# A change to a kernel

A Trainium2 kernel in raw Bass. Each change is traced through the code before it is run; then its result is given, and at the end why.

## The inputs

From the reference program:

~~~python
D_MODEL = 2048
BATCH = 1
SEQ = 512
DEPTH = 1
HEAD_DIM = 64
MIX_WIDTH = D_MODEL
NSA_HEADS = MIX_WIDTH // 2 // HEAD_DIM
NSA_KV_HEADS = NSA_HEADS // 4
NSA_GROUP = NSA_HEADS // NSA_KV_HEADS
SWA_HEADS = (MIX_WIDTH - NSA_HEADS * HEAD_DIM) // HEAD_DIM
SWA_KV_HEADS = SWA_HEADS // 8
SWA_GROUP = SWA_HEADS // SWA_KV_HEADS
CMP_LEN = 32
CMP_STRIDE = 16
CMP_HIDDEN = 4 * HEAD_DIM
SEL_BLOCK = 64
N_SEL = 16
NSA_WINDOW = 512
SWA_WINDOW = 128
NUM_BUCKETS = 32
REL_MAX_DISTANCE = 1024
N_BIAS_HEADS = NSA_HEADS + SWA_HEADS
D_FF = -(-8 * D_MODEL // (3 * 256)) * 256
QBLOCK = 128
RMS_EPS = 1e-5
NEG_INF = -1e30
FORCE_SCORE = 1e6
SPLIT_SIZES = (
    NSA_HEADS * HEAD_DIM,
    NSA_KV_HEADS * HEAD_DIM, NSA_KV_HEADS * HEAD_DIM,
    NSA_KV_HEADS * HEAD_DIM, NSA_KV_HEADS * HEAD_DIM,
    NSA_KV_HEADS * HEAD_DIM, NSA_KV_HEADS * HEAD_DIM,
    NSA_HEADS * 3,
    SWA_HEADS * HEAD_DIM,
    SWA_KV_HEADS * HEAD_DIM, SWA_KV_HEADS * HEAD_DIM,
)
def setup_inputs(seed: int = 0) -> dict:
    key = jax.random.key(seed)
    ks = jax.random.split(key, 18)
    f32 = jnp.float32
    nrm = lambda k, shape, s: jax.random.normal(k, shape, f32) * s
    return {
        "x": nrm(ks[0], (BATCH, SEQ, D_MODEL), 1.0),
        "rel_bias": nrm(ks[1], (NUM_BUCKETS, N_BIAS_HEADS), 0.5),
        "norm_mix": 1.0 + nrm(ks[2], (DEPTH, D_MODEL), 0.02),
        "norm_ffn": 1.0 + nrm(ks[3], (DEPTH, D_MODEL), 0.02),
        "w_in": nrm(ks[4], (DEPTH, D_MODEL, PROJ_WIDTH), D_MODEL ** -0.5),
        "b_in": nrm(ks[5], (DEPTH, PROJ_WIDTH), 0.02),
        "cmp_pos_k": nrm(ks[6], (DEPTH, CMP_LEN, HEAD_DIM), 0.1),
        "cmp_pos_v": nrm(ks[7], (DEPTH, CMP_LEN, HEAD_DIM), 0.1),
        "cmp_k_w1": nrm(ks[8], (DEPTH, CMP_LEN * HEAD_DIM, CMP_HIDDEN), (CMP_LEN * HEAD_DIM) ** -0.5),
        "cmp_k_w2": nrm(ks[9], (DEPTH, CMP_HIDDEN, HEAD_DIM), CMP_HIDDEN ** -0.5),
        "cmp_v_w1": nrm(ks[10], (DEPTH, CMP_LEN * HEAD_DIM, CMP_HIDDEN), (CMP_LEN * HEAD_DIM) ** -0.5),
        "cmp_v_w2": nrm(ks[11], (DEPTH, CMP_HIDDEN, HEAD_DIM), CMP_HIDDEN ** -0.5),
        "sinks": nrm(ks[12], (DEPTH, SWA_HEADS), 1.0),
        "w_out": nrm(ks[13], (DEPTH, MIX_WIDTH, D_MODEL), MIX_WIDTH ** -0.5),
        "w_gate": nrm(ks[14], (DEPTH, D_MODEL, D_FF), D_MODEL ** -0.5),
        "w_up": nrm(ks[15], (DEPTH, D_MODEL, D_FF), D_MODEL ** -0.5),
        "w_down": nrm(ks[16], (DEPTH, D_FF, D_MODEL), D_FF ** -0.5),
        "norm_final": 1.0 + nrm(ks[17], (D_MODEL,), 0.02),
    }
def setup_inputs(seed=0):
    import zlib
    import numpy as np
    out = dict(_drawn_inputs(seed))
    spreads = {}
    factors = {'norm_mix': 8.0,
     'norm_ffn': 4.053,
     'b_in': 2.941,
     'cmp_pos_k': 8.0,
     'sinks': 28.849,
     'norm_final': 8.004,
     'cmp_pos_v': 8.0}
    for name, (base, spread) in spreads.items():
        noise = np.random.default_rng([zlib.crc32(name.encode()), seed]).standard_normal(out[name].shape)
        drawn = base * np.exp(spread * noise) if base else spread * noise
        out[name] = __import__('jax').numpy.asarray(drawn.astype(out[name].dtype))
    for name, factor in factors.items():
        out[name] = (out[name] * factor).astype(out[name].dtype)
    return out
~~~

## The kernel

This version passes the check below. Parts that the changes do not touch are left out, as marked.

~~~python
import math
from contextlib import ExitStack
import numpy as np
import concourse.bass as bass
from concourse import mybir
F32 = mybir.dt.float32
F32R = mybir.dt.float32r
ALU = mybir.AluOpType
ACT = mybir.ActivationFunctionType
AX = mybir.AxisListType
P = 128
SEQ = 512
D_MODEL = 2048
HEAD_DIM = 64
NSA_HEADS = 16
NSA_KV = 4
SWA_HEADS = 16
HEADS = NSA_HEADS + SWA_HEADS
# ... lines 19 to 22 left out
NUM_BUCKETS = 32
# ... lines 24 to 28 left out
KT = D_MODEL // P
TT = SEQ // P
N_CMP = (SEQ - CMP_LEN) // CMP_STRIDE + 1
UNIT_KT = 4
UNIT_COLS = 512
UNIT = UNIT_KT * UNIT_COLS
# ... lines 35 to 49 left out
MINIS_PER_RUN = KT // MINI_KT
# ... lines 51 to 53 left out
def bucket_of_distance():
    exact = NUM_BUCKETS // 2
# ... lines 56 to 58 left out
    large = exact + (ratio * np.float32(NUM_BUCKETS - exact)).astype(np.int32)
    return np.where(d < exact, d, np.minimum(large, NUM_BUCKETS - 1))
def in_units():
    units = []
    for g, (c0, n, tile) in enumerate(IN_RUNS):
        kt = UNIT // n
        units += [(g, k, kt, c0, n, tile) for k in range(0, KT, kt)]
# ... lines 66 to 69 left out
N_OUT = KT // UNIT_KT
# ... lines 71 to 73 left out
HALF_KT = KT // 2
# ... lines 75 to 123 left out
    before = sum(16 for past in OUT_SLOTS for at in past.values() if at == slot)
# ... lines 125 to 131 left out
ROUNDS = HEADS // 4
# ... lines 133 to 200 left out
def split_steps():
    steps = []
    for t in range(KT // 2):
        after = next(x for x in OUT_AFTER if ITEMS[x][1] // 2 == t)
# ... lines 205 to 212 left out
EARLY = [(i, t) for i in EARLY_BANK for t in range(UNIT_KT)]
# ... lines 214 to 220 left out
def build(nc, x, rel_bias, norm_mix, norm_ffn, w_in, b_in, cmp_pos_k, cmp_pos_v, cmp_k_w1,
# ... lines 222 to 226 left out
    bias_dram = nc.dram_tensor("bias_scratch", [HEADS, P, BIAS_W], F32)
    with ExitStack() as ctx:
        def sb(name, shape, dt=F32):
            return ctx.enter_context(nc.sbuf_tensor(name, shape, dt))
        def sem(name):
            return ctx.enter_context(nc.semaphore(name))
        ident = sb("ident", [P, P])
# ... lines 234 to 242 left out
        with ExitStack() as front:
# ... lines 244 to 247 left out
            act_hi = first("act_hi", [P, KT, SEQ], F32R)
            act_lo = first("act_lo", [P, KT, SEQ], F32R)
# ... lines 250 to 270 left out
        banks = [ctx.enter_context(nc.psum_tensor(f"bank{i}", [P, SEQ], F32)) for i in range(8)]
        SETS = [banks[0:4], banks[4:8]]
        def tile_of(t):
            return proj_q[:, t, :] if t < K_S else proj_kv[:, t - K_S, :]
        x_chunk = [proj_kv[:, 4 * s:4 * s + 4, :] for s in range(2)]
        x_stage = [proj_kv[:, 8 + s, :] for s in range(X_RING)]
        bias_rows = prob_x[0:HEADS, :]
        rel_rows = proj_q[0:HEADS, 9, 0:NUM_BUCKETS]
        rel_t = proj_q[0:HEADS, 9, 128:128 + NUM_BUCKETS]
        vec_rows = proj_q[:, 10, 0:P]
# ... lines 281 to 290 left out
        blocks = [x_chunk[s].rearrange("p a b -> p (a b)")[:, 0:16 * ROWS_C].rearrange(
# ... lines 292 to 383 left out
        up_stage = temps[:, 1536:2048]
        h_stage = late[:, 4 * UNIT:5 * UNIT].rearrange("p (s h c) -> p s h c", s=2, h=2)
        h_last = late[:, 4 * UNIT:5 * UNIT].rearrange("p (f t a c) -> p f t a c", f=2, t=2, a=2)
        H_HOME = [("B11", 0), ("B11", 1), ("T1", 0), ("T1", 1), ("B21", 0), ("B21", 1), ("T2", 0)]
        def h_flat(r):
            return half_of(xc, H_HOME[r][0], H_HOME[r][1], PIECE_AT)
        def h_operand(r):
            return h_flat(r).rearrange("p (h k t) -> p h k t", h=2, k=4)
        def sums(name, half):
            at = PIECE_AT if name == "T2" else 0
            return half_of(x_plain, name, half, at).rearrange("p (q i c) -> p q i c", q=2, i=2)
        sum_11, sum_7, sum_3 = sums("T2", 1), sums("T3", 0), sums("T3", 1)
        sum_4, sum_u, sum_5 = sums("B22", 0), sums("B22", 1), sums("T4", 0)
        y_junk = half_of(x_plain, "T2", 0, 0)
        y_rows = [[sum_11, sum_3], [sum_4, sum_7]]
        g_final = quad(LAST_DOWN, "B22")
        last_hi = [late[:, 3 * UNIT:4 * UNIT]] + [half_of(xc, *H_HOME[r], 0) for r in (0, 2, 4)]
        last_lo = [half_of(xc, "T4", 1, 0)] + [half_of(xc, *H_HOME[r], 0) for r in (1, 3, 5)]
        b_tile = vecs[:, 0:PROJ_TILES]
        g_mix = vecs[:, 32:32 + KT]
        g_ffn = vecs[:, 32 + KT:32 + 2 * KT]
        pos = [vecs[:, 64 + CMP_LEN * s:64 + CMP_LEN * (s + 1)] for s in range(2)]
        norm_in = sem("norm_in")
        consts_in = sem("consts_in")
        rel_in = sem("rel_in")
        w2_in = sem("w2_in")
        rel_read = sem("rel_read")
        setup_pool = sem("setup_pool")
        ident_made = sem("ident_made")
        valid_made = sem("valid_made")
        ones_made = sem("ones_made")
        setup_pe = sem("setup_pe")
        vecs_ready = sem("vecs_ready")
        bias_built = sem("bias_built")
        bias_saved = sem("bias_saved")
        x_in = [sem(f"x_in{s}") for s in range(2)]
        xT_ready = sem("xT_ready")
        x_staged = sem("x_staged")
        first_in = [sem(f"first_in{t}") for t in range(UNIT_KT - 1)]
        first_hi = sem("first_hi")
        first_lo = sem("first_lo")
        xg_staged = sem("xg_staged")
        act_hi_done = sem("act_hi_done")
        act_lo_done = sem("act_lo_done")
        squared = sem("squared")
        square_added = sem("square_added")
        sum_ready = sem("sum_ready")
        mean_ready = sem("mean_ready")
        root_ready = sem("root_ready")
        raw_in = [sem(f"raw_in{s}") for s in range(RAW)]
        hi_done = sem("hi_done")
        lo_done = sem("lo_done")
        unit_done = sem("unit_done")
        bank_read = sem("bank_read")
        biased = sem("biased")
        dve_chain = sem("dve_chain")
        w1_in = [sem(f"w1_in{s}") for s in range(2)]
        gate_exp = sem("gate_exp")
        gate_made = sem("gate_made")
        prep_pe = sem("prep_pe")
        blocks_made = sem("blocks_made")
        gelu_done = sem("gelu_done")
        v_copied = sem("v_copied")
        hid_copied = sem("hid_copied")
        kc_made = sem("kc_made")
        prep_done = sem("prep_done")
        mini_in = [sem(f"mini_in{s}") for s in range(MINI_RAW)]
        mini_hi_done = sem("mini_hi_done")
        mini_lo_done = sem("mini_lo_done")
        mini_done = sem("mini_done")
        mini_read = sem("mini_read")
        mini_biased = sem("mini_biased")
        table_in = [sem(f"table_in{s}") for s in range(8)]
        stack_hi = sem("stack_hi")
        stack_lo = sem("stack_lo")
        scored = sem("scored")
        masked = sem("masked")
        exped = sem("exped")
        normed = sem("normed")
        factor_made = sem("factor_made")
        third_copied = sem("third_copied")
        first_transposed = sem("first_transposed")
        third_transposed = sem("third_transposed")
# ... lines 467 to 529 left out
        CONSTS = 13
# ... lines 531 to 560 left out
                    los.append((len(his), src, k_hi[f:f + 64, :], k_lo[d:d + 64, :], 1.0))
            return his, los
        def stack_part(r, part):
            count = len(stack_sources(r)[0])
            if part is None:
                return 0, count
            per = -(-count // STACK_PARTS)
            return per * part, min(count, per * (part + 1))
        def last_bank(i, dq):
            return banks[4 * (i % 2) + dq]
        def unit_at(step):
            if step < N_IN:
                return IN_UNITS[step][2], IN_UNITS[step][4]
            return UNIT_KT, UNIT_COLS
        def out_raw(n):
            if n == 0:
                return mini_raw[:, :, :].rearrange("p s c -> p (s c)")
            return raw[:, (OUT0 + n) % RAW, :]
        def raw_unit(slot, kt=UNIT_KT, cols=UNIT_COLS):
            return raw[:, slot, :].rearrange("p (t c) -> p t c", t=kt)
        def rows(w, r0, kt, c0, cols):
            return w[bass.ds(r0, kt * P), bass.ds(c0, cols)].rearrange("(t p) c -> p t c", p=P)
        block = ctx.enter_context(nc.Block())
        @block.sync
        def _(sp):
            def load(src, step, i=0, per=0, kt=UNIT_KT):
                slot = step % RAW
                if step >= RAW:
                    sp.wait_ge(lo_done, step - RAW + 1 + per * i)
                sp.dma_start(raw_unit(slot, kt), src).then_inc(raw_in[slot], 16)
            def load_in(step):
                _, k, kt, c0, n, _ = IN_UNITS[step]
                load(rows(w_in, P * k, kt, c0, n), step, kt=kt)
            def load_x(c):
                if c >= 2:
                    sp.wait_ge(xT_ready, 4 * (c - 1))
                sp.dma_start(x_chunk[c % 2], x[:, UNIT_COLS * c:UNIT_COLS * (c + 1)].rearrange(
                    "(i p) c -> p i c", p=P)).then_inc(x_in[c % 2], 16)
            def load_first(t):
# ... lines 600 to 607 stand in the diff
            sp.dma_start(vec_rows[48:48 + KT, :], norm_ffn[0].rearrange("(r c) -> r c", c=P))\
              .then_inc(consts_in, 16)
            for c0, n, tile in BIAS_RUNS:
                sp.dma_start(vec_rows[tile:tile + n // P, :],
                              b_in[c0:c0 + n].rearrange("(r c) -> r c", c=P)).then_inc(consts_in, 16)
            sp.dma_start(vec_rows[PROJ_TILES:32, :], b_in[0:P].rearrange("(r c) -> r c", c=P))\
              .then_inc(consts_in, 16)
            for s, p in enumerate((cmp_pos_k[0], cmp_pos_v[0])):
                for half in range(2):
                    sp.dma_start(vec_rows[64 + 32 * s:96 + 32 * s, 64 * half:64 * half + 64], p)\
                       .then_inc(consts_in, 16)
            sp.dma_start(rel_rows, rel_bias).then_inc(rel_in, 16)
            sp.dma_start(sink_sb[:, 0, :], bass.AP(sinks.tensor, sinks.offset,
                                                    [[0, P], [1, SWA_HEADS]])).then_inc(rel_in, 16)
            load_x(2)
            load_in(2)
            load_x(3)
            load_in(3)
            load_in(4)
            sp.dma_start(w1[0], cmp_k_w1[0].rearrange("(j p) m -> p j m", p=P))\
              .then_inc(w1_in[0], 16)
            load_in(5)
            load_in(6)
            sp.wait_ge(bias_built, 2)
            sp.dma_start(w1[1], cmp_v_w1[0].rearrange("(j p) m -> p j m", p=P))\
              .then_inc(w1_in[1], 16)
            load_in(7)
            for step in range(8, N_IN):
                load_in(step)
                if step == 11:
                    sp.wait_ge(prep_pe, PREP["hidden0"])
                    for half in range(2):
                        sp.dma_start(w2k[:, :, half, :], cmp_k_w2[0].rearrange(
                            "(k p) d -> p k d", p=P)).then_inc(w2_in, 16)
                    sp.dma_start(w2v, cmp_v_w2[0].rearrange("(k p) d -> p k d", p=P))\
                      .then_inc(w2_in, 16)
                if step < 16:
                    for c in (2 * COPIES * (step - 8), 2 * COPIES * (step - 8) + COPIES):
# ... lines 646 to 661 left out
            def load_out(n):
                slot = (OUT0 + n) % RAW
                dst = out_raw(n).rearrange("p (t c) -> p t c", t=UNIT_KT)
                for half in range(2):
                    sp.dma_start(dst[:, :, HALF_COLS * half:HALF_COLS * (half + 1)],
                                 rows(w_out, UNIT_COLS * n, UNIT_KT, HALF_K * half, HALF_COLS))\
# ... lines 668 to 681 left out
            for item in range(-1, N_ITEMS):
                for h in range(4, HEADS):
# ... lines 684 to 824 left out
            def load_unit(dq):
                slot = QUAD_SLOT[GROUPS][dq]
                sp.dma_start(slot_flat(slot).rearrange("p (t c) -> p t c", t=UNIT_KT),
                             rows(w_down, UNIT_COLS * LAST_BLOCK, UNIT_KT, UNIT_COLS * dq, UNIT_COLS))\
# ... lines 829 to 875 left out
        def _(pool):
            nc.gpsimd.memset(ident[:, :], 0.0).then_inc(setup_pool, 1)
            nc.gpsimd.memset(valid[:, :], 1.0).then_inc(setup_pool, 1)
            pool.wait_ge(setup_pool, 2)
            nc.gpsimd.affine_select(out=ident[:, :], in_=ident[:, :], compare_op=ALU.not_equal,
# ... lines 881 to 885 left out
            for k in range(KT):
# ... lines 887 to 925 left out
        def _(act):
# ... lines 927 to 934 left out
            def first_split_hi(t):
                act.wait_ge(first_in[t] if t < UNIT_KT - 1 else raw_in[0], 16)
                cols = slice(UNIT_COLS * t, UNIT_COLS * (t + 1))
                nc.scalar.activation(w_hi[:, 0, cols], raw[:, 0, cols], ACT.Copy)\
                  .then_inc(first_hi if t < UNIT_KT - 1 else hi_done, 1)
            def input_tile(k):
                ps = SETS[1][k % 4]
                act.wait_ge(xT_ready, k + 1)
                if k >= X_RING:
                    act.wait_ge(squared, k - X_RING + 1)
                nc.scalar.activation(act_hi[:, k, :], ps[:, :], ACT.Copy,
                                     scale=g_mix[:, k:k + 1])
                nc.scalar.activation(x_stage[k % X_RING], ps[:, :], ACT.Copy).then_inc(x_staged, 1)
# ... lines 948 to 953 left out
            def mini_bias(run):
                for t in range(2):
                    act.wait_ge(mini_read, 2 * run + t + 1)
                    tile = MINI_RUNS[run][1] + t
                    p = tile_of(tile)
                    nc.scalar.activation(p, p, ACT.Identity, bias=b_tile[:, tile:tile + 1])\
                      .then_inc(mini_biased, 1)
            def root(n):
                act.wait_ge(mean_ready, n)
                nc.scalar.activation(square[0], sumsq, ACT.Sqrt).then_inc(root_ready, 1)
            def add_bias(g):
                for t in range(IN_TILES[g]):
                    n = tiles_before(g) + t + 1
                    act.wait_ge(bank_read, n)
                    p = tile_of(IN_RUNS[g][2] + t)
                    nc.scalar.activation(p, p, ACT.Identity,
                                         bias=b_tile[:, IN_RUNS[g][2] + t:IN_RUNS[g][2] + t + 1])\
                      .then_inc(biased, 1)
            def stack_hi_of(r, part=None):
                first, last = stack_part(r, part)
                if first == 0:
                    if PLACE[r] >= 2:
                        act.wait_ge(scored, 4 * first_item(ORDER[PLACE[r] - 1]))
                    if run_of(first_queries(r)) is None:
                        act.wait_ge(biased, ALL_READ)
                    else:
                        act.wait_ge(mini_biased, 2 * run_of(first_queries(r)) + 2)
                for n in range(first, last):
                    src, dst, scale = stack_sources(r)[0][n]
                    if r == 0 and n in (3, 6):
                        mini_hi_of(MINI_RING + (n > 3))
                    nc.scalar.activation(dst, src, ACT.Copy, scale=scale).then_inc(stack_hi, 1)
            act.dma_start(vec_rows[32:32 + KT, :], norm_mix[0].rearrange("(r c) -> r c", c=P))\
               .then_inc(norm_in, 16)
            act.wait_ge(ones_made, 1)
            nc.scalar.activation(cstats[:, 0, 0:1], ones[:, 0:1], ACT.Copy)
            act.wait_ge(vecs_ready, 1)
            for c in range(4):
# ... lines 992 to 1000 stand in the diff
                if step < N_IN:
                    split_hi(step)
                if step in (8, 11):
                    s = (8, 11).index(step)
                    act.wait_ge(prep_pe, PREP[f"hidden{s}"])
                    nc.scalar.activation(hidden[s], banks[4 * s][0:ROWS_C, 0:CMP_HIDDEN],
                                         ACT.Gelu_apprx_tanh).then_inc(gelu_done, 1)
                if step - 2 in IN_LAST:
                    add_bias(IN_LAST.index(step - 2))
                if step == 15:
                    act.wait_ge(biased, tiles_before(4))
                    g_rows = tile_of(GATE)[0:N_GATES, :]
                    nc.scalar.activation(g_rows, g_rows, ACT.Exp, scale=-1.0).then_inc(gate_exp, 1)
                if step == N_IN:
                    mini_hi_of(0)
                    mini_hi_of(1)
            act.wait_ge(unit_done, N_IN - 1)
            act.wait_ge(lo_done, N_IN - 1)
            stack_hi_of(0)
            for m in minis_of(0):
                mini_hi_of(m)
            def exps(x):
                kind, h = ITEMS[x]
                if kind == "c":
                    act.wait_ge(masked, 4 * x + 4)
                    p = prob_c[:, :, h % 4:h % 4 + 2, :]
                    nc.scalar.activation(p, p, ACT.Exp).then_inc(exped, 1)
                    return
                n = HEAD_INDEX[x]
                for i in range(TT):
                    act.wait_ge(masked, 4 * x + i + 1)
                    off, keys = key_columns(kind, i)
                    p = prob[n % 3][:, off:off + P * len(keys)]
                    nc.scalar.activation(p, p, ACT.Exp, scale=-1.0, bias=stats[:, n % 4, 0, i:i + 1],
                                         accum_out=stats[:, n % 4, 1, i:i + 1]).then_inc(exped, 1)
                if kind == "b":
                    nc.scalar.activation(stats[:, n % 4, 2, :], stats[:, n % 4, 0, :], ACT.Exp,
                                         bias=sink_sb[:, 0, h - NSA_HEADS:h - NSA_HEADS + 1])\
# ... lines 1039 to 1122 left out
            for t in range(2 * UNIT_KT, 3 * UNIT_KT):
# ... lines 1124 to 1126 left out
            for t in range(3 * UNIT_KT, KT):
# ... lines 1128 to 1183 left out
            def raise_b(name):
# ... lines 1185 to 1192 left out
                for part in range(2):
                    act.wait_ge(b_raised, HALF_KT * n + 4 * part + 4)
                    cols = slice(PIECE * part, PIECE * (part + 1))
# ... lines 1196 to 1198 left out
            def t_hi_of(n):
# ... lines 1200 to 1207 left out
                for part in range(2):
                    cols = slice(PIECE * part, PIECE * (part + 1))
# ... lines 1210 to 1222 left out
            for part in range(2):
                cols = slice(PIECE * part, PIECE * (part + 1))
# ... lines 1225 to 1341 left out
        def _(dve):
# ... lines 1343 to 1347 left out
            def split_lo(step, i=0, per=0):
                kt, cols = unit_at(step)
                dve.wait_ge(hi_done, step + 1 + per * i)
                n = kt * cols
                src = out_raw(step - OUT0) if step >= OUT0 else raw[:, step % RAW, 0:n]
                nc.vector.tensor_tensor(w_lo[:, step % RING, 0:n], src,
                                        w_hi[:, step % RING, 0:n].bitcast(F32), ALU.subtract)\
                  .then_inc(lo_done, 1)
            def add_square(k, n):
                dve.wait_ge(squared, n + 1)
                sq = in_square[n % 4] if n < KT else square[n % 2]
# ... lines 1359 to 1363 left out
            def first_split_lo(t):
                if t < UNIT_KT - 1:
# ... lines 1366 to 1368 left out
                cols = slice(UNIT_COLS * t, UNIT_COLS * (t + 1))
                nc.vector.tensor_tensor(w_lo[:, 0, cols], raw[:, 0, cols],
                                        w_hi[:, 0, cols].bitcast(F32), ALU.subtract)\
                  .then_inc(first_lo if t < UNIT_KT - 1 else lo_done, 1)
            def input_tile(k):
                dve.wait_ge(x_staged, k + 1)
                nc.vector.scalar_tensor_tensor(act_lo[:, k, :], SETS[1][k % 4][:, :],
                                               g_mix[:, k:k + 1], act_hi[:, k, :].bitcast(F32),
                                               ALU.mult, ALU.subtract).then_inc(act_lo_done, 1)
# ... lines 1378 to 1381 left out
                then(nc.vector.tensor_scalar(t, t, -0.5, 1.5, ALU.mult, ALU.add))
                if made is None:
                    then(nc.vector.tensor_tensor(y, y, t, ALU.mult))
                else:
                    nc.vector.tensor_tensor(y, y, t, ALU.mult).then_inc(made, 1)
                    dve.wait_ge(made, count)
            def mean_square(bank, n):
                dve.wait_ge(sum_ready, n)
                dve.wait_ge(square_added, KT * n)
                nc.vector.tensor_scalar(sumsq, bank[:, :], 1.0 / D_MODEL, RMS_EPS, ALU.mult, ALU.add)\
                  .then_inc(mean_ready, 1)
            def rstd_of(n):
                dve.wait_ge(mean_ready, n)
                dve.wait_ge(root_ready, n)
                newton(sumsq, square[0], rstd, square[1])
            def scale_group(g):
                dve.wait_ge(unit_done, IN_LAST[g] + 1)
                if IN_RUNS[g][2] in (K_S, K_W):
                    dve.wait_ge(prep_pe, PREP["hidden0" if IN_RUNS[g][2] == K_S else "hidden1"])
                for t in range(IN_TILES[g]):
                    nc.vector.tensor_tensor(tile_of(IN_RUNS[g][2] + t), SETS[g % 2][t][:, :], rstd,
                                            ALU.mult).then_inc(bank_read, 1)
            def mini_lo_of(m):
                dve.wait_ge(mini_hi_done, m + 1)
                nc.vector.tensor_tensor(mini_lo[:, m % MINI_RING, :], mini_raw[:, m % MINI_RAW, :],
                                        mini_hi[:, m % MINI_RING, :].bitcast(F32), ALU.subtract)\
                  .then_inc(mini_lo_done, 1)
            def mini_out(run):
                dve.wait_ge(mini_done, MINIS_PER_RUN * (run + 1))
                for t in range(2):
                    nc.vector.tensor_tensor(tile_of(MINI_RUNS[run][1] + t), banks[MINI_AT[t]][:, :],
                                            rstd, ALU.mult).then_inc(mini_read, 1)
            nc.vector.memset(ones[:, :], 1.0).then_inc(ones_made, 1)
            nc.vector.memset(kc_hi[:, :, :].bitcast(F32), 0.0).then_inc(ones_made, 1)
            nc.vector.memset(kc_lo[:, :, :].bitcast(F32), 0.0).then_inc(ones_made, 1)
            dve.wait_ge(setup_pe, 1)
            nc.vector.tensor_copy(vecs[:, 32:32 + KT], banks[0][:, 0:KT]).then_inc(vecs_ready, 1)
            dve.wait_ge(vecs_ready, 1)
# ... lines 1420 to 1432 stand in the diff
            dve.wait_ge(setup_pe, 3)
# ... lines 1434 to 1440 stand in the diff
            bucket = bucket_of_distance()
            runs = []
            for b in sorted(set(bucket.tolist())):
                ds = np.flatnonzero(bucket == b)
                runs.append((b, int(ds[0]), int(ds[-1])))
            for b, d0, d1 in runs:
                n = d1 - d0 + 1
                last = nc.vector.tensor_copy(bias_rows[:, SEQ - 1 - d1:SEQ - d0],
                                             rel_t[:, b:b + 1].to_broadcast([HEADS, n]))
            last.then_inc(bias_built, 1)
            for b, d0, d1 in runs:
                d1 = min(d1, SWA_WINDOW - 1)
                if d0 <= d1:
                    n = d1 - d0 + 1
                    last = nc.vector.tensor_copy(
                        bias_rows[:, BIAS_W + SEQ - 1 - d1:BIAS_W + SEQ - d0],
                        rel_t[:, b:b + 1].to_broadcast([HEADS, n]))
            last.then_inc(bias_built, 1)
            dve.wait_ge(rel_in, 16 * 2)
            nc.vector.tensor_scalar(sink_sb[:, 1, :], sink_sb[:, 0, :], -1.0, None, ALU.mult)\
              .then_inc(ones_made, 1)
            def make_blocks(s):
                for t in range(2):
                    for half in range(2):
                        src = tile_of((K_C, V_C)[s] + t)[64 * half:64 * half + 64, :]
                        for lp in range(2):
                            for jj in range(2):
                                v = src[:, CMP_STRIDE * jj + lp:]
                                v = bass.AP(src.tensor, v.offset,
                                            [list(src.ap[0]), [2, 8], [CMP_STRIDE, N_CMP]])
                                pv = pos[s][64 * half:64 * half + 64, :]
                                pv = bass.AP(pv.tensor, pv.offset + CMP_STRIDE * jj + lp,
                                             [list(pv.ap[0]), [2, 8], [0, N_CMP]])
                                last = nc.vector.tensor_tensor(
                                    blocks[s][64 * lp:64 * lp + 64, 8 * jj:8 * jj + 8, 2 * t + half, :],
                                    v, pv, ALU.add)
                last.then_inc(blocks_made, 1)
            def prepare(step):
# ... lines 1479 to 1503 left out
                elif step == 16:
                    dve.wait_ge(prep_pe, PREP["kc"])
                    dve.wait_ge(ones_made, 4)
# ... lines 1507 to 1635 left out
            for step in range(5, N_IN + 2):
                if step < N_IN:
                    split_lo(step)
# ... lines 1639 to 1652 left out
            for x in range(N_ITEMS + 3):
# ... lines 1654 to 1665 left out
                if x == ROUND_LAST0:
                    split_lo(OUT0)
# ... lines 1668 to 1671 left out
                if x == N_ITEMS + 1:
                    split_lo(OUT0 + 1)
# ... lines 1674 to 1764 left out
            for t in range(2 * UNIT_KT, 3 * UNIT_KT):
# ... lines 1766 to 1768 left out
            split_lo(OUT0 + 2)
            for t in range(3 * UNIT_KT, KT):
# ... lines 1771 to 1775 left out
            split_lo(OUT0 + 3)
# ... lines 1777 to 1844 left out
            def x_lo_of(name, part):
                cols = slice(PIECE * part, PIECE * (part + 1))
# ... lines 1847 to 2087 left out
            for i in range(TT):
# ... lines 2089 to 2105 left out
                newton(mean, stats[:, 1, 0, i:i + 1], rows_rstd, t, out_rstd, i + 1)
                dve.wait_ge(g_final_in, 16)
                dve.wait_ge(y_made, 4 * i + 4)
                for q in range(2):
                    y = y_rows[i // 2][1][:, q, i % 2, :]
                    cols = slice(1024 * q + 512, 1024 * q + 1024)
                    last = nc.vector.scalar_tensor_tensor(y, y, rows_rstd, g_final[:, cols],
                                                          ALU.mult, ALU.mult)
                last.then_inc(out_scaled[1], 1)
        @block.tensor
        def _(pe):
            def unit(step, x_hi, x_lo, dst, first, last, i=0, per=0, kt=UNIT_KT, cols=UNIT_COLS,
                     before=None):
                if step >= 1:
                    pe.wait_ge(lo_done, step + 1 + per * i)
                wh = w_hi[:, step % RING, 0:kt * cols].rearrange("p (t c) -> p t c", t=kt)
                wl = w_lo[:, step % RING, 0:kt * cols].rearrange("p (t c) -> p t c", t=kt)
                for t in range(kt):
                    if before is not None:
                        before(t)
                    for c in range(cols // P):
                        cs = slice(P * c, P * (c + 1))
                        start, stop = first and t == 0, last and t == kt - 1
                        nc.tensor.matmul(dst[c][:, :], wh[:, t, cs], x_lo(t), start=start, stop=False)
                        nc.tensor.matmul(dst[c][:, :], wl[:, t, cs], x_hi(t), start=False, stop=False)
                        done = nc.tensor.matmul(dst[c][:, :], wh[:, t, cs], x_hi(t), start=False,
                                                stop=stop)
                done.then_inc(unit_done, 1)
            def act_unit(step, k0, dst, kt=UNIT_KT, cols=UNIT_COLS, i=0, per=0, before=None):
                unit(step, lambda t: act_hi[:, k0 + t, :], lambda t: act_lo[:, k0 + t, :], dst,
                     k0 == 0, k0 + kt == KT, i, per, kt, cols, before)
            def in_unit(step):
                g, k, kt, _, n, _ = IN_UNITS[step]
                def first_group(t):
                    if step == 0:
                        if t < kt - 1:
                            pe.wait_ge(first_lo, t + 1)
                        else:
# ... lines 2144 to 2156 stand in the diff
                        t = nc.tensor.transpose(SETS[1][k % 4][:, P * i:P * (i + 1)],
# ... lines 2158 to 2163 stand in the diff
                  .then_inc(sum_ready, 1)
            def prepare(name):
                kind, s = name.rstrip("01234"), int(name[-1]) if name[-1].isdigit() else 0
                if kind == "hidden":
                    pe.wait_ge(w1_in[s], 16)
                    pe.wait_ge(blocks_made, s + 1)
                    for j in range(16):
                        last = nc.tensor.matmul(banks[4 * s][0:ROWS_C, 0:CMP_HIDDEN],
                                                blocks[s][:, j, :, :].rearrange("p h n -> p (h n)"),
                                                w1[s][:, j, :], start=j == 0, stop=j == 15)
                elif kind == "hidT":
                    pe.wait_ge(gelu_done, s + 1)
                    for k in range(2):
                        last = nc.tensor.transpose(
                            banks[(5, 6)[s]][:, ROWS_C * k:ROWS_C * (k + 1)],
                            hidden[s][:, P * k:P * (k + 1)], ident[0:ROWS_C, 0:ROWS_C])
                elif kind == "kc":
                    pe.wait_ge(hid_copied, 1)
                    pe.wait_ge(w2_in, 16 * 3)
                    for k in range(2):
                        last = nc.tensor.matmul(banks[7][:, 0:ROWS_C],
                                                w2k[:, k, :, :].rearrange("p r d -> p (r d)"),
                                                hid_k[:, k, :], start=k == 0, stop=k == 1)
                elif kind == "gates":
                    pe.wait_ge(gate_made, 1)
                    for j in range(TT):
                        last = nc.tensor.transpose(banks[5][:, N_GATES * j:N_GATES * (j + 1)],
                                                   tile_of(GATE)[0:N_GATES, P * j:P * (j + 1)],
                                                   ident[0:N_GATES, 0:N_GATES])
                elif kind == "vc":
                    pe.wait_ge(hid_copied, 2)
                    for h in range(NSA_KV):
                        for k in range(2):
                            last = nc.tensor.matmul(banks[4][:, HEAD_DIM * h:HEAD_DIM * (h + 1)],
                                                    hid_v[:, k, h, :, :].rearrange("p r c -> p (r c)"),
                                                    w2v[:, k, :], start=k == 0, stop=k == 1)
                else:
                    _, t, bank = V_TILES[s]
                    if s == 0:
                        pe.wait_ge(biased, tiles_before(3))
                        pe.wait_ge(hid_copied, 2)
                    elif s == 1:
                        pe.wait_ge(kc_made, 1)
                    elif s == 2:
                        pe.wait_ge(kc_made, 2)
                    elif s == 3:
                        pe.wait_ge(gate_made, 2)
                    else:
                        pe.wait_ge(mini_biased, 2)
                    for j in range(TT):
                        last = nc.tensor.transpose(bank[:, P * j:P * (j + 1)],
                                                   tile_of(t)[:, P * j:P * (j + 1)], ident[:, :])
                last.then_inc(prep_pe, 1)
            pe.wait_ge(ident_made, 1)
            pe.wait_ge(norm_in, 16)
            nc.tensor.transpose(banks[0][:, 0:KT], vec_rows[32:32 + KT, :],
                                ident[32:32 + KT, 32:32 + KT]).then_inc(setup_pe, 1)
            transpose_input(0)
# ... lines 2222 to 2235 stand in the diff
            pe.wait_ge(mean_ready, 1)
            for step in range(4, N_IN):
                if step == 8:
                    pe.wait_ge(gelu_done, 1)
                if step == 12:
                    pe.wait_ge(gelu_done, 2)
                in_unit(step)
                for name in PREP_AFTER.get(step, ()):
                    pe.wait_ge(bank_read, tiles_before(IN_UNITS[step][0]))
                    prepare(name)
            def score(x):
                kind, h = ITEMS[x]
                slot = (PLACE[h // 4] + 1) % 2
                if x == first_item(h // 4):
                    pe.wait_ge(stack_lo, STACK_BEFORE[PLACE[h // 4] + 1])
                def queries(head, i):
                    at = SEQ * (head % 4) + P * i
                    return w_hi[:, slot, at:at + P]
                if kind == "c":
                    if x >= 1:
                        pe.wait_ge(masked, 4 * x)
                    for i in range(TT):
                        for e in range(2):
                            at = 64 * i + 32 * e
                            nc.tensor.matmul(banks[0][:, at:at + 32], queries(h + e, i),
                                             kc_lo[:, h // 4, :], start=True, stop=False)
                            last = nc.tensor.matmul(banks[0][:, at:at + 32], queries(h + e, i),
                                                    kc_hi[:, h // 4, :], start=False, stop=True)
                        last.then_inc(scored, 1)
                    return
                k_hi = 2 * SEQ if kind == "w" else 0
                for i in range(TT):
                    b, to = S_BANK[i]
                    if ITEMS[x - 1][0] != "c":
                        pe.wait_ge(masked, 4 * (x - 1) + max(2, i + 1))
                    elif i == TT - 1:
                        pe.wait_ge(masked, 4 * x)
                    elif x >= 2:
# ... lines 2274 to 2281 left out
            def transpose_first(x):
# ... lines 2283 to 2288 left out
                if kind == "c":
                    pe.wait_ge(normed, NORM_BEFORE[x] + 1)
                    for i in range(TT):
                        last = nc.tensor.transpose(
                            banks[T_AT[0]][:, P * i:P * (i + 1)],
                            prob_c[:, i, :, :].rearrange("p h c -> p (h c)"), ident[:, :])
# ... lines 2295 to 2298 left out
                for i in range(TT):
                    pe.wait_ge(normed, NORM_BEFORE[x] + i + 1)
                    off, keys = key_columns(kind, i)
                    for m, j in enumerate(keys):
                        b, col = where[j]
                        col += P * (i - j)
                        if b < 2:
                            last = nc.tensor.transpose(banks[T_AT[b]][:, col:col + P],
                                                       prob[n % 3][:, off + P * m:off + P * (m + 1)],
                                                       ident[:, :])
                last.then_inc(first_transposed, 1)
            def transpose_third(x):
                n = HEAD_INDEX[x]
                pe.wait_ge(copied, COPY_BEFORE[x] + 1)
                for i in (2, 3):
                    off, _ = key_columns("s", i)
                    last = nc.tensor.transpose(banks[T_AT[2]][:, P * (i - 2):P * (i - 1)],
                                               prob[n % 3][:, off + 2 * P:off + 3 * P], ident[:, :])
# ... lines 2317 to 2347 left out
            def out_tile(n, i, t):
                step, kt, toks = OUT0 + n, UNIT_KT * n + t, slice(P * i, P * (i + 1))
                wh = w_hi[:, step % RING, :].rearrange("p (t c) -> p t c", t=UNIT_KT)[:, t, :]
                wl = w_lo[:, step % RING, :].rearrange("p (t c) -> p t c", t=UNIT_KT)[:, t, :]
# ... lines 2352 to 2354 left out
                return nc.tensor.matmul(dst[:, :], act_hi[:, kt, toks], wh, start=False,
                                        stop=kt == KT - 1)
            def out_unit(n):
                pe.wait_ge(oa_lo, UNIT_KT * (n + 1))
                pe.wait_ge(lo_done, OUT0 + n + 1)
                for i in range(TT):
                    if n == 0 and i in EARLY_BANK:
                        continue
                    for t in range(UNIT_KT):
                        done = out_tile(n, i, t)
                done.then_inc(unit_done, 1)
            def early_tiles(x):
                if x == EARLY_STEP[0]:
                    pe.wait_ge(mini_read, 2 * len(MINI_RUNS))
                    pe.wait_ge(oa_lo, UNIT_KT)
# ... lines 2370 to 2413 left out
            def mini(m):
# ... lines 2415 to 2420 left out
                for t in range(MINI_KT):
                    for c in range(2):
                        cs, dst, kt = slice(P * c, P * (c + 1)), banks[MINI_AT[c]], MINI_KT * k + t
# ... lines 2424 to 2427 left out
                        done = nc.tensor.matmul(dst[:, :], wh[:, t, cs], act_hi[:, kt, :],
                                                start=False, stop=kt == KT - 1)
# ... lines 2430 to 2453 left out
            def turn(name):
# ... lines 2455 to 2461 left out
                for j in range(4):
# ... lines 2463 to 2465 left out
                    for t in (2 * j, 2 * j + 1):
                        for i in range(2):
                            at = HALF_TOK * (t % 2) + P * i
                            last = nc.tensor.transpose(
                                bank[:, at:at + P],
                                x2[:, 2 * half + i, HALF_K * kh + P * t:HALF_K * kh + P * (t + 1)],
                                ident[:, :])
                    last.then_inc(turned, 1)
            def first_piece(k, x, half, first, last):
# ... lines 2475 to 2477 left out
                for t in range(4):
                    cols = slice(PIECE * (k % 2) + HALF_TOK * t, PIECE * (k % 2) + HALF_TOK * (t + 1))
                    for a in range(2):
                        cs = slice(P * a, P * (a + 1))
# ... lines 2482 to 2516 left out
            def product(n, e, bank, start):
                x = X_OPERAND[PRODUCTS[e]]
                for part in range(2):
# ... lines 2520 to 2525 left out
                    for t in range(4):
                        cols = slice(PIECE * part + HALF_TOK * t, PIECE * part + HALF_TOK * (t + 1))
                        for a in range(2):
                            cs, dst = slice(P * a, P * (a + 1)), bank[:, HALF_TOK * a:HALF_TOK * (a + 1)]
# ... lines 2530 to 2564 left out
            def row_product(n, e, first, start):
# ... lines 2566 to 2569 left out
                for part in range(2):
# ... lines 2571 to 2574 left out
                    for t in range(2):
                        for i in range(2):
                            toks, dst = slice(P * i, P * (i + 1)), banks[first + i]
# ... lines 2578 to 2616 left out
            def last_down(i, dq):
                wh, wl = (w.rearrange("p (t c) -> p t c", t=4) for w in (last_hi[dq], last_lo[dq]))
                toks = slice(P * (i % 2), P * (i % 2 + 1))
# ... lines 2620 to 2657 left out
~~~

## The check

Each version is built for the chip and then run in the instruction-level simulator with its race detector on. The run must end, and the outputs must be finite and agree with the reference within bounds. A version can fail by a data race, a semaphore race, a deadlock, NaN or inf, wrong values, a read of memory that it has not written, or a refusal by the build. The simulator fills memory that was never written with NaN and refuses most reads of bytes that still belong to an earlier tile.

## Change 1, to the kernel above

~~~diff
--- before.py
+++ after.py
@@ -600,8 +600,14 @@
                 _, k, kt, c0, n, _ = IN_UNITS[0]
                 sp.dma_start(raw_unit(0, kt)[:, t, :], rows(w_in, P * (k + t), 1, c0, n)[:, 0, :])\
                   .then_inc(first_in[t] if t < kt - 1 else raw_in[0], 16)
-            load_x(0)
-            for t in range(UNIT_KT):
+            def load_first_x(half):
+                cols = slice(2 * P * half, 2 * P * (half + 1))
+                sp.dma_start(x_chunk[0][:, :, cols],
+                             x[:, cols].rearrange("(i p) c -> p i c", p=P)).then_inc(x_in[0], 16)
+            load_first_x(0)
+            load_first(0)
+            load_first_x(1)
+            for t in range(1, UNIT_KT):
                 load_first(t)
             load_x(1)
             load_in(1)
@@ -992,9 +998,9 @@
                 if c >= 1:
                     split_hi(c)
                 for k in range(4 * c, 4 * c + 4):
-                    input_tile(k)
                     if c == 0:
                         first_split_hi(k)
+                    input_tile(k)
             split_hi(4)
             root(1)
             for step in range(5, N_IN + 2):
@@ -1420,13 +1426,14 @@
             for k in range(KT):
                 if k >= 4 and k % 4 == 0:
                     split_lo(k // 4)
-                input_tile(k)
                 if k < 4:
                     first_split_lo(k)
+                input_tile(k)
                 if k >= 2:
                     add_square(k - 2, k - 2)
             for k in (KT - 2, KT - 1):
                 add_square(k, k)
+            split_lo(4)
             dve.wait_ge(setup_pe, 2)
             nc.vector.tensor_copy(vecs[:, 0:32], SETS[1][1][:, 0:32]).then_inc(vecs_ready, 1)
             nc.vector.tensor_copy(vecs[:, 32 + KT:P], SETS[1][1][:, 32 + KT:P]).then_inc(vecs_ready, 1)
@@ -1434,7 +1441,6 @@
             nc.vector.tensor_scalar(rel_t, SETS[1][2][0:HEADS, 0:NUM_BUCKETS], -1.0, None, ALU.mult)\
               .then_inc(rel_read, 1)
             mean_square(SETS[1][0], 1)
-            split_lo(4)
             rstd_of(1)
             dve.wait_ge(rel_read, 1)
             then(nc.vector.memset(bias_rows[:, 0:2 * BIAS_W], MASKED))
@@ -2144,13 +2150,18 @@
                             pe.wait_ge(lo_done, 1)
                     if t == 2 and step < 3:
                         transpose_input(step + 1)
+                    if t == 2 and step == 3:
+                        transpose_vectors()
+                        sum_squares(SETS[1][0], 1)
                     pe.wait_ge(act_lo_done, k + t + 1)
                 if k == 0 and g >= 2:
                     pe.wait_ge(bank_read, tiles_before(g - 1))
                 act_unit(step, k, SETS[g % 2], kt, n, before=first_group if g == 0 else None)
             def transpose_input(c):
-                pe.wait_ge(x_in[c % 2], 16 * (c // 2 + 1))
+                pe.wait_ge(x_in[c % 2], 16 * (c // 2 + 1 + (c == 2)))
                 for k in range(4 * c, 4 * c + 4):
+                    if k == 2:
+                        pe.wait_ge(x_in[0], 16 * 2)
                     if k >= 4:
                         pe.wait_ge(act_lo_done, k - 3)
                     for i in range(TT):
@@ -2158,6 +2169,14 @@
                                                 x_chunk[c % 2][:, i, P * (k % 4):P * (k % 4 + 1)],
                                                 ident[:, :])
                     t.then_inc(xT_ready, 1)
+            def transpose_vectors():
+                pe.wait_ge(act_lo_done, KT)
+                pe.wait_ge(consts_in, 16 * CONSTS)
+                nc.tensor.transpose(SETS[1][1][:, 0:P], vec_rows, ident[:, :]).then_inc(setup_pe, 1)
+                pe.wait_ge(rel_in, 16 * 2)
+                nc.tensor.transpose(SETS[1][2][0:HEADS, 0:NUM_BUCKETS], rel_rows,
+                                    ident[0:NUM_BUCKETS, 0:NUM_BUCKETS]).then_inc(setup_pe, 1)
+                pe.wait_ge(ones_made, 1)
             def sum_squares(bank, n):
                 pe.wait_ge(square_added, KT * n)
                 nc.tensor.matmul(bank[:, :], ones[:, :], sumsq, start=True, stop=True)\
@@ -2222,14 +2241,6 @@
             pe.wait_ge(vecs_ready, 1)
             for step in range(3):
                 in_unit(step)
-            pe.wait_ge(act_lo_done, KT)
-            pe.wait_ge(consts_in, 16 * CONSTS)
-            nc.tensor.transpose(SETS[1][1][:, 0:P], vec_rows, ident[:, :]).then_inc(setup_pe, 1)
-            pe.wait_ge(rel_in, 16 * 2)
-            nc.tensor.transpose(SETS[1][2][0:HEADS, 0:NUM_BUCKETS], rel_rows,
-                                ident[0:NUM_BUCKETS, 0:NUM_BUCKETS]).then_inc(setup_pe, 1)
-            pe.wait_ge(ones_made, 1)
-            sum_squares(SETS[1][0], 1)
             in_unit(3)
             pe.wait_ge(vecs_ready, 3)
             pe.wait_ge(rel_read, 1)
~~~

### Trace

1. The diff, hunk by hunk.
- Hunk 1 (sync queue): `load_x(0)` becomes two DMAs, `load_first_x(0)` and `load_first_x(1)`. Each fills 256 columns of `x_chunk[0]` and adds 16 to `x_in[0]`. `load_first(0)` is issued between them.
- Hunk 2 (ScalarE): for c = 0, `first_split_hi(k)` now precedes `input_tile(k)`. Touches `first_in`, `raw_in[0]`, `first_hi`, `hi_done`, `w_hi` slot 0.
- Hunk 3 (VectorE): `first_split_lo(k)` precedes `input_tile(k)`; `split_lo(4)` is placed before `wait_ge(setup_pe, 2)`.
- Hunk 4 (VectorE): the old `split_lo(4)` after `mean_square` is removed.
- Hunk 5 (TensorE): at step 3, t = 2, `transpose_vectors()` and `sum_squares(SETS[1][0], 1)` run; `transpose_input` waits for `16 * (c // 2 + 1 + (c == 2))` and, at k = 2, for `x_in[0]` at 32.
- Hunk 6: defines `transpose_vectors`, writing `SETS[1][1]` and `SETS[1][2]`.
- Hunk 7: removes the same block from before `in_unit(3)`.

2. The increments of `x_in[0]`. Three DMAs now add to it: `load_first_x(0)`, `load_first_x(1)` and `load_x(2)`. The total is 48. `x_in[1]` gets `load_x(1)` and `load_x(3)`, total 32. The thresholds in `transpose_input`: c = 0 gives 16·(0+1+0) = 16; c = 1 gives 16 on `x_in[1]`; c = 2 gives 16·(1+1+1) = 48; c = 3 gives 16·(1+1+0) = 32 on `x_in[1]`. The k = 2 wait asks for 32. Each threshold is reachable, so none hangs.

3. What the c = 0 wait must guarantee. For k = 0 and 1 the transposes read `x_chunk[0][:, i, 0:128]` and `[:, i, 128:256]`, the columns of `load_first_x(0)`. The only guard is `pe.wait_ge(x_in[0], 16)`. Does the value 16 mean that half 0 has landed? The sync queue issues
`load_first_x(0)`, `load_first(0)`, `load_first_x(1)`.
`load_first_x` has no wait, and the printed body of `load_first` is a `dma_start` with `then_inc`. Both halves are therefore in flight together on one semaphore.

4. The Trainium skill, "DMA: Bandwidth & Descriptors", states that each engine of a DMA adds its own +1, that only the full count means all data landed, that completion is not first-in-first-out per issuing queue, and that a wait on a semaphore shared by two DMAs in flight can pass on the later DMA's early completions. Each half spans 128 partitions and so 16 engines. A value of 16 can be 16 from half 0, or 10 from half 0 and 6 from half 1. Nothing orders the increments of half 1 after the wait for 16. The wait is met by different increments, and the transposes of k = 0 can start on bytes not yet loaded. This is a semaphore race, present in the program's structure on every schedule, and it sits at the first `transpose_input(0)`, which follows only the waits on `ident_made` and `norm_in`.

5. The other two waits on `x_in[0]`. Can `load_x(2)` contribute to the 32 at k = 2? It is issued after `sp.wait_ge(xT_ready, 4 * (c - 1))`, which is 4. `xT_ready` reaches 4 after the transposes of k = 3, which come after the k = 2 wait on TensorE. So 32 can only be both halves in full. The 48 at c = 2 is the sum of all three DMAs and is unambiguous as well. The overwrite of `x_chunk[0]` by `load_x(2)` is held by the same `xT_ready` wait.

6. ScalarE and VectorE order for k < 4. ScalarE: `first_split_hi(0)` waits on `first_in[0]` at 16 and adds to `first_hi`; `input_tile(0)` waits on `xT_ready` at 1. For k = 3 it waits on `raw_in[0]` and adds 1 to `hi_done`, still before `split_hi(1)`. These waits depend on DMAs that the sync queue issues without waits, and on TensorE's `transpose_input(0)`, which needs neither engine's split. VectorE: the waits of `first_split_lo` are left out (lines 1366 to 1368). Its increments keep their order: `first_lo` 1, 2, 3, then `lo_done` 1 before `split_lo(1)`. No cycle appears in the printed lines.

7. The moved `split_lo(4)`. It waits for `hi_done` at 5, which `split_hi(4)` gives after ScalarE's `input_tile(15)`. It now stands before the `vecs` copies, so `vecs_ready`, `rel_read` and `mean_ready` come after it. Could `split_hi(4)` wait on any of those? Its body and `RING` are left out. What TensorE needs from VectorE inside `in_unit(3)` is `ones_made` at 1, `lo_done` at 4 (`split_lo(3)`, at k = 12), `act_lo_done` at 16 and `square_added` at 16. All four are raised before `split_lo(4)` in VectorE's order, so TensorE finishes unit 3 and raises `unit_done` to 4 without it. A wait of `split_hi(4)` on `unit_done` up to 4 is then met. `root(1)` follows `split_hi(4)` and waits on `mean_ready` 1, which follows `split_lo(4)` and `sum_ready`: a chain, no loop. `lo_done` still counts 1, 2, 3, 4, 5 in order.

8. Whether the moved block runs. It needs g = 0 and t = 2 at step 3. `IN_RUNS` is left out; the first run has kt = `UNIT_KT` = 4 by `load_first` and `first_in`, so steps 0 to 3 are group 0 with k = 0, 4, 8, 12, and `first_group(2)` is called at step 3. The block runs once, and `setup_pe` reaches 2 and 3, `sum_ready` 1.

9. PSUM use of the moved block. Group 0 accumulates in `SETS[0]`, banks 0 to 3. The transposes write banks 5 and 6 and `sum_squares` writes bank 4 with `start=True`. The Trainium skill, "PSUM — Partial Sum Buffer", limits the clearing of written-bits to the bank of the output, so the open sums in banks 0 to 3 are untouched. Are banks 4 to 6 still being read? Their last readers are the `input_tile` calls for k = 12, 13, 14. VectorE's read precedes `act_lo_done`, and it waits on `x_staged` at k + 1, raised by ScalarE's second read. `pe.wait_ge(act_lo_done, KT)` opens `transpose_vectors` and covers both engines.

10. Waits removed with hunk 7: `act_lo_done` 16, `consts_in` 208, `rel_in` 32, `ones_made` 1, and `square_added` 16 inside `sum_squares`. Each reappears in hunk 6 or in the call in hunk 5. The sync queue issues the constants before `load_x(2)`, so they do not depend on step 3. Step 4 writes `SETS[1]` only after `vecs_ready` 3, `rel_read` 1 and `mean_ready` 1, which still follow `in_unit(3)`.

11. Legality of the new DMA. Destination `x_chunk[0][:, :, cols]` is [128, 4, 256]; the source `x[:, cols]` rearranged is [128, 4, 256], with contiguous runs of 1024 bytes. Shapes and dtype agree, and the two destinations are disjoint.

12. Weighing. One fault stands: `pe.wait_ge(x_in[0], 16)` at c = 0 with both `load_first_x` DMAs incrementing `x_in[0]` unordered. It is met at the very first input transpose. The same defect could show as an unordered read of `x_chunk[0]`, a data race, but that read follows the ambiguous wait. The remaining moves close on printed waits. The version should fail with a semaphore race on `x_in[0]`.

Verdict before the run: it fails with a semaphore race (chance of passing: 7 in 100).

### Result

The version failed with a semaphore race.

~~~text
SemaphoreRace: PE (I-8527) waits for semaphore $113 x_in0 >= 16, which can be met by SP (I-52) (incremented it to 16) and also by SP (I-54) (incremented it to 32): on hardware the wait may pass after either.
~~~

## Trying a fix

Steps 3 and 4 found it: I-52 and I-54 are the two `load_first_x` halves, both counted by `x_in0`, $113, at PE's wait for 16. Half 0 needs its own count. `w2_in` is idle until after `hidden0`, costs no extra semaphore, and needs its total raised.

~~~diff
--- before.py
+++ after.py
@@ -604,5 +604,6 @@
                 cols = slice(2 * P * half, 2 * P * (half + 1))
                 sp.dma_start(x_chunk[0][:, :, cols],
-                             x[:, cols].rearrange("(i p) c -> p i c", p=P)).then_inc(x_in[0], 16)
+                             x[:, cols].rearrange("(i p) c -> p i c", p=P))\
+                  .then_inc((w2_in, x_in[0])[half], 16)
             load_first_x(0)
             load_first(0)
@@ -2159,8 +2160,11 @@
                 act_unit(step, k, SETS[g % 2], kt, n, before=first_group if g == 0 else None)
             def transpose_input(c):
-                pe.wait_ge(x_in[c % 2], 16 * (c // 2 + 1 + (c == 2)))
+                if c == 0:
+                    pe.wait_ge(w2_in, 16)
+                else:
+                    pe.wait_ge(x_in[c % 2], 16 * (c // 2 + 1))
                 for k in range(4 * c, 4 * c + 4):
                     if k == 2:
-                        pe.wait_ge(x_in[0], 16 * 2)
+                        pe.wait_ge(x_in[0], 16)
                     if k >= 4:
                         pe.wait_ge(act_lo_done, k - 3)
@@ -2199,5 +2203,5 @@
                 elif kind == "kc":
                     pe.wait_ge(hid_copied, 1)
-                    pe.wait_ge(w2_in, 16 * 3)
+                    pe.wait_ge(w2_in, 16 * 4)
                     for k in range(2):
                         last = nc.tensor.matmul(banks[7][:, 0:ROWS_C],
~~~

Half 0 alone can give `w2_in` 16, because the three later loads follow `prep_pe` and so PE's wait; their total becomes 64. On `x_in[0]`, 16 is half 1, and `load_x(2)` follows `xT_ready` 4, giving 32. A left-out wait on `w2_in` would break the count, though none is likely. The moved splits and vector transposes may hide a second fault, since their left-out neighbours were not traced. Chance of passing: 84 in 100.

The patched version passed the check.

The run confirms the new counts and that no left-out wait on `w2_in` was upset, which the forecast had only called likely; the patched version was not run on a chip. The patch cures the fault and keeps the split load and the overlap of its halves. It gives up a dedicated count: `w2_in` now serves two purposes, so its total of 64 depends on the first x load. The moved splits and transposes were run only together, so the run does not judge each move alone.

## Why change 1 failed

The rule that decides the case comes from the Trainium skill, "DMA: Bandwidth & Descriptors": engines finish independently, and two DMAs in flight on one semaphore can fill a count together. A chip is exposed too: the transposes of k = 0 and 1 could read columns 0 to 255 of `x_chunk[0]` before they land (not run). Before the change, `load_x(2)` shared `x_in[0]` but was issued only after the wait for 16, behind `xT_ready`.

The trace in hindsight. Steps 3 and 4 decided it, and step 5 rightly cleared the other two waits on `x_in[0]`. Steps 6 and 7 rested on left-out lines (the waits of `first_split_lo`, the body of `split_hi`, `RING`), and step 8 inferred group 0 without `IN_RUNS`. The patched version keeps those reorderings, the moved `split_lo(4)` and `transpose_vectors`, so these doubts are settled for the simulator check only. The data race that step 12 named as the other possible form is the same defect, and counting the halves on different semaphores removes it.

To carry over. When one load is split into several DMAs that can be in flight together, check every wait below their full total on the shared semaphore: such a wait does not say which part has landed unless each part is counted on a semaphore that no other DMA in flight raises, or the later part is issued only after a wait that puts it behind the earlier part's full count or behind the wait in question.
